# A change to a kernel

A Trainium2 kernel in raw Bass. Each change is traced through the code before it is run; then its result is given, and at the end why.

## The inputs

From the reference program:

~~~python
D_MODEL = 1024
BATCH = 1
SEQ = 512
DEPTH = 1
CHUNK = 64
MEM_LEN = 256
HEAD_DIM = 64
SB_HEADS = 8
SB_WIDTH = SB_HEADS * HEAD_DIM
POOL_WINDOWS = (2, 4, 8, 16)
POOL_GROUPS = 4
POOL_GROUP_DIM = 64
POOL_WIDTH = POOL_GROUPS * POOL_GROUP_DIM
X_HEADS = 4
X_WIDTH = X_HEADS * HEAD_DIM
N_BRANCH = 3
IN_COLS = 3 * SB_WIDTH + POOL_WIDTH + X_WIDTH + N_BRANCH * D_MODEL
Q_BLOCK = 128
N_GROUPS = 4
EXPERTS_PER_GROUP = 4
N_EXPERTS = N_GROUPS * EXPERTS_PER_GROUP
TOP_K = 2
EXPERT_FF = 512
EPS = 1e-6
kernel_name = "stickbreak_pool_memxattn_hiermoe_trunk"
_drawn_inputs = setup_inputs
def setup_inputs(seed: int = 0) -> dict:
    key = jax.random.key(seed)
    ks = jax.random.split(key, 24)
    f = jnp.float32
    L, D = DEPTH, D_MODEL
    def nrm(k, shape, fan_in):
        return jax.random.normal(k, shape, f) * (fan_in ** -0.5)
    def gain(k, shape):
        return 1.0 + 0.02 * jax.random.normal(k, shape, f)
    return {
        "x": jax.random.normal(ks[0], (BATCH, SEQ, D), f),
        "mem": jax.random.normal(ks[1], (BATCH, MEM_LEN, D), f),
        "norm_mix": gain(ks[2], (L, D)),
        "norm_mem": gain(ks[3], (L, D)),
        "w_in": nrm(ks[4], (L, D, IN_COLS), D),
        "w_pool": nrm(ks[5], (L, POOL_GROUPS, POOL_GROUP_DIM, POOL_GROUP_DIM), POOL_GROUP_DIM),
        "pool_scale": gain(ks[6], (L, POOL_WIDTH)),
        "w_kv_mem": nrm(ks[7], (L, D, 2 * X_WIDTH), D),
        "w_up_sb": nrm(ks[8], (L, SB_WIDTH, D), SB_WIDTH),
        "w_up_pool": nrm(ks[9], (L, POOL_WIDTH, D), POOL_WIDTH),
        "w_up_x": nrm(ks[10], (L, X_WIDTH, D), X_WIDTH),
        "w_out": nrm(ks[11], (L, D, D), D),
        "norm_ffn": gain(ks[12], (L, D)),
        "w_group": nrm(ks[13], (L, D, N_GROUPS), D),
        "b_group": 0.01 * jax.random.normal(ks[14], (L, N_GROUPS), f),
        "w_router": nrm(ks[15], (L, D, N_EXPERTS), D),
        "b_router": 0.01 * jax.random.normal(ks[16], (L, N_EXPERTS), f),
        "w_gate": nrm(ks[17], (L, N_EXPERTS, D, EXPERT_FF), D),
        "w_up": nrm(ks[18], (L, N_EXPERTS, D, EXPERT_FF), D),
        "w_down": nrm(ks[19], (L, N_EXPERTS, EXPERT_FF, D), EXPERT_FF),
        "norm_final": gain(ks[20], (D,)),
    }
def setup_inputs(seed=0):
    import zlib
    import numpy as np
    out = dict(_drawn_inputs(seed))
    spreads = {}
    factors = {'norm_mix': 2.848,
     'norm_mem': 8.0,
     'pool_scale': 11.289,
     'b_group': 35.248,
     'b_router': 52.688,
     'norm_final': 8.689,
     'norm_ffn': 8.0}
    for name, (base, spread) in spreads.items():
        noise = np.random.default_rng([zlib.crc32(name.encode()), seed]).standard_normal(out[name].shape)
        drawn = base * np.exp(spread * noise) if base else spread * noise
        out[name] = __import__('jax').numpy.asarray(drawn.astype(out[name].dtype))
    for name, factor in factors.items():
        out[name] = (out[name] * factor).astype(out[name].dtype)
    return out
~~~

## The kernel

This version passes the check below. Parts that the changes do not touch are left out, as marked.

~~~python
from contextlib import ExitStack
import concourse.bass as bass
from concourse import mybir
F32 = mybir.dt.float32
F32R = mybir.dt.float32r
BF16 = mybir.dt.bfloat16
I32 = mybir.dt.int32
U32 = mybir.dt.uint32
ALU = mybir.AluOpType
ACT = mybir.ActivationFunctionType
AX_X = mybir.AxisListType.X
P = 128
EPS = 1e-6
BIG = 1e30
NEG = -float(2 ** 100)
D = 1024
S = 512
MEM = 256
DH = 64
HEADS = 8
XHEADS = 4
SBW = 512
PW = 256
XW = 256
NG, EPG, NE, FF = 4, 4, 16, 512
KD = D // P
TB = S // P
MB = MEM // P
COL_K, COL_V, COL_U, COL_QX, COL_G = 512, 1024, 1536, 1792, 2048
SCALE = DH ** -0.5
OVER = (2 * S - 1) // P
TILES = NE + OVER
SLOT_TILES = TILES + 1
NO_ROW = 4 * S
CW = 2048
SPLIT = 3
RAW = 3
RAW_MOE = 12
RAW_OVER = 6
IN_FLIGHT = 4
FULL = 64
C_QX, C_U, C_KM, C_VM = 0, 1, 2, 3
C_V = (6, 9)
C_PAIR = (4, 5, 7, 8)
C_MERGE = 10
PER_DP = 6
C_OUT = C_MERGE + PER_DP * (KD // 2)
C_MOE = C_OUT + 4
PER_E = 6
C_OVER = C_MOE + PER_E * NE
DIRECT = 4
assert PER_DP % SPLIT == 0 and PER_E % SPLIT == 0 and RAW_MOE == 2 * PER_E and NE % 2 == 0
ZOFF = {0: 0, 1: 512, 3: 896, 2: 1024}
ZN = {sb: S - P * sb for sb in range(TB)}
ZW = 1280
def stage_map(base):
    at = {}
    o = base
    for name, size in (("const", 10080), ("ring_hi", 4 * CW * SPLIT), ("ring_lo", 4 * CW * SPLIT),
                       ("raw", 4 * CW * RAW), ("m", 98304), ("t", 30720)):
        at[name] = o
        o += size
    at["end"] = o
    return at
def build_trunk(nc, x, mem, norm_mix, norm_mem, w_in, w_pool, pool_scale, w_kv_mem, w_up_sb,
# ... lines 66 to 71 left out
    def sb(name, shape, dt, region, offset=None):
        size = 1
        for n in shape[1:]:
            size *= n
        size *= 2 if dt == BF16 else 4
        if offset is None:
            offset = cursor.get(region, 0)
            cursor[region] = offset + (size + 31) // 32 * 32
        return nc.alloc_sbuf_tensor_at(name, shape, dt, offset=at[region] + offset)
    KB = 1024
# ... lines 82 to 113 left out
    before = sb("before", [P, NE, NE], F32, "const")
# ... lines 115 to 216 left out
    SUM_PE, SUM_DVE = (1, 2), (0, 3)
    LAST_ORDER = (0, 3, 1, 2)
    w_diag = sb("w_diag", [P, len(SUM_PE), 2, P], F32, "t", 28 * KB)
    junk3 = sb("junk3", [P, D], F32, "m", 52 * KB)
    ps = nc.alloc_psum_tensor("ps", [P, 8 * 512], F32)
    def bank(b, n=1):
        return ps[:, 512 * b:512 * (b + n)]
    GATE_BANK = ((6, 7), (0, 1), (4, 5))
    def value_bank(m):
        return bank(7 if m < HEADS - 2 else m - 4)
    def sum_bank(t):
        return bank(2, 2) if t == SUM_PE[0] else bank(0, 2)
    def gate_pair(g):
        return bank(GATE_BANK[g][0], 2).rearrange("p (c t) -> p c t", c=2)
    h2_rows = nc.dram_tensor("h2_rows", [S, D], F32, kind="Internal").ap()
    y_rows = nc.dram_tensor("y_rows", [2 * S, D], F32, kind="Internal").ap()
    ctx = ExitStack()
    with ctx:
        sems = {}
        def sem(name):
            sems[name] = ctx.enter_context(nc.semaphore(name))
            return sems[name]
# ... lines 239 to 241 left out
        gain_in = sem("gain_in")
        mem_in = sem("mem_in")
        sp_free = sem("sp_free")
        x_in = [sem(f"x_in{t}") for t in range(TB)]
        small_in = sem("small_in")
        raw_full = [sem(f"raw_full{s}") for s in range(RAW_MOE)]
        hi_ready = sem("hi_ready")
        lo_ready = sem("lo_ready")
        chunk_used = sem("chunk_used")
        act_c = sem("act_c")
        dve_c = sem("dve_c")
        consts_r = sem("consts_r")
        ss_ready = sem("ss_ready")
        std_ready = sem("std_ready")
        xn_ready = sem("xn_ready")
        gains_ps = sem("gains_ps")
        gains_ready = sem("gains_ready")
        memT_ps = sem("memT_ps")
        memT_h = sem("memT_h")
        memT_l = sem("memT_l")
        hT_ps = sem("hT_ps")
        hT_h = sem("hT_h")
        hT_l = sem("hT_l")
        proj_h = sem("proj_h")
        proj_l = sem("proj_l")
        pool_d = sem("pool_d")
        pool_ps = sem("pool_ps")
        pool_h = sem("pool_h")
        pool_l = sem("pool_l")
        q_ps = sem("q_ps")
        qx_half = sem("qx_half")
        qx_lo_a = sem("qx_lo_a")
        v_ps = sem("v_ps")
        v_h = sem("v_h")
        v_l = sem("v_l")
        qk_h = sem("qk_h")
        qk_l = sem("qk_l")
        xs_ps = sem("xs_ps")
        xs_max = sem("xs_max")
        xs_exp = sem("xs_exp")
        xs_norm = sem("xs_norm")
        xt_ps = sem("xt_ps")
        xt_h = sem("xt_h")
        xt_l = sem("xt_l")
        xo_ps = sem("xo_ps")
        xo_x = sem("xo_x")
        xo_sum = sem("xo_sum")
        xo_h = sem("xo_h")
        xo_l = sem("xo_l")
        z_ps = sem("z_ps")
        z_ln = sem("z_ln")
        z_soft = sem("z_soft")
        soft_h = sem("soft_h")
        soft_l = sem("soft_l")
        tail_ps = sem("tail_ps")
        a_exp = sem("a_exp")
        a_h = sem("a_h")
        a_l = sem("a_l")
        av_ps = sem("av_ps")
        av_x = sem("av_x")
        av_sum = sem("av_sum")
        av_h = sem("av_h")
        av_l = sem("av_l")
        g_sig = sem("g_sig")
        b_used = sem("b_used")
        b_add = sem("b_add")
        mg_ready = sem("mg_ready")
        mg_h = sem("mg_h")
        mg_l = sem("mg_l")
        xres_in = sem("xres_in")
        x2_half = sem("x2_half")
        x2_ready = sem("x2_ready")
        o_ps = sem("o_ps")
        gffn_in = sem("gffn_in")
        gfin_in = sem("gfin_in")
        h2_ready = sem("h2_ready")
        x2T_ps = sem("x2T_ps")
        x2T_a = sem("x2T_a")
        x2T_v = sem("x2T_v")
        sq_a = sem("sq_a")
        ms_a = sem("ms_a")
        place_ready = sem("place_ready")
        wrg_ready = sem("wrg_ready")
        lg_ps = sem("lg_ps")
        r_max = sem("r_max")
        r_exp = sem("r_exp")
        onehot_ready = sem("onehot_ready")
        rank_ps = sem("rank_ps")
        route_ready = sem("route_ready")
        sel_ready = sem("sel_ready")
        rows_ps = sem("rows_ps")
        rows_ready = sem("rows_ready")
        h2_out = sem("h2_out")
        pool_free = sem("pool_free")
        xe_clear = sem("xe_clear")
        x_col_set = sem("x_col_set")
        y_col_set = sem("y_col_set")
        xe_in = [sem("xe_in0"), sem("xe_in1")]
        xe_ps = sem("xe_ps")
        xe_h = sem("xe_h")
        xe_l = sem("xe_l")
        silu_ready = sem("silu_ready")
        act_ready = sem("act_ready")
        at_ps = sem("at_ps")
        at_h = sem("at_h")
        at_l = sem("at_l")
        y_a = sem("y_a")
        y_v = sem("y_v")
        y_out = [sem("y_out0"), sem("y_out1")]
        ye_free = sem("ye_free")
        y_back = [[sem(f"y_back{t}_{r}") for r in range(2)] for t in range(TB)]
        over_done = sem("over_done")
        diag_ready = sem("diag_ready")
        sum_ps = sem("sum_ps")
        comb_ready = sem("comb_ready")
        res_ready = sem("res_ready")
        out_done = sem("out_done")
        block = ctx.enter_context(nc.Block())
        def raw_slot(c):
            c0 = c[0]
            if c0 < C_MOE:
                return raw_a[:, c0 % RAW, :], raw_full[c0 % RAW]
            s = (c0 - C_MOE) % RAW_MOE if c0 < C_OVER else (c0 - C_OVER) % RAW_OVER
            return raw_moe[s], raw_full[s]
        def raw_count(c):
            c0, i, per = c
            if c0 < C_MOE:
                n, ring = c0 // RAW + 1, RAW
            else:
                m = c0 - C_MOE if c0 < C_OVER else c0 - C_OVER
                ring = RAW_MOE if c0 < C_OVER else RAW_OVER
                s = m % ring
                n = (len(range(s, C_MOE, RAW)) if s < RAW else 0) + m // ring + 1
                if c0 >= C_OVER:
                    n += (C_OVER - C_MOE) // RAW_MOE
            return FULL * n if i is None else FULL * n + i * (FULL * (per // ring))
        def split_count(c, less=0):
            n = upto(c, less)
            return n - DIRECT if c[0] >= C_MOE + DIRECT else n
        def upto(c, less=0):
            c0, i, per = c
            n = c0 + 1 - less
            return n if i is None else n + i * per
        def split_hi(act, c, width=CW):
            buf, full = raw_slot(c)
            act.wait_ge(full, raw_count(c))
            if C_MOE + DIRECT <= c[0] < C_MOE + DIRECT + SPLIT and c[1] is None:
                act.wait_ge(chunk_used, C_MOE)
            elif c[0] >= SPLIT or c[1] is not None:
                act.wait_ge(chunk_used, upto(c, SPLIT))
            act.activation(ring_hi[:, c[0] % SPLIT, 0:width], buf[:, 0:width], ACT.Copy).then_inc(hi_ready, 1)
        def split_lo(dve, c, width=CW):
            buf, _ = raw_slot(c)
            s = c[0] % SPLIT
            dve.wait_ge(hi_ready, split_count(c))
            dve.tensor_tensor(ring_lo[:, s, 0:width], buf[:, 0:width],
                              ring_hi[:, s, 0:width].bitcast(F32), ALU.subtract).then_inc(lo_ready, 1)
        def K(c0, i=None, per=0):
            return (c0, i, per)
        def after(eng, c):
            eng.wait_ge(chunk_used, upto(c))
        def width_of(c0):
            if C_MERGE <= c0 < C_OUT:
                return (CW, CW, CW, CW // 2, CW // 4, CW // 4)[(c0 - C_MERGE) % PER_DP]
            return CW
        SUMMED = (0, 1, 3, 5, 7)
        def rows_of(t, r):
            return y_rows[2 * t * P:2 * (t + 1) * P, :].rearrange("(p r) d -> p r d", r=2)[:, r, :]
        def head_rows(h):
            return slice(DH * h, DH * h + DH)
        def stacked(st, h):
            return st[:, 2 * h:2 * h + 2, :].rearrange("p b d -> p (b d)")
        def blocks(ap):
            return ap.rearrange("p (r h d) -> p r h d", h=2, d=DH)
        def three(pe, out_ap, l_hi, l_lo, r_hi, r_lo, start, stop):
            pe.matmul(out_ap, l_hi, r_hi, start=start, stop=False, skip_group_check=True)
            pe.matmul(out_ap, l_hi, r_lo, start=False, stop=False, skip_group_check=True)
            return pe.matmul(out_ap, l_lo, r_hi, start=False, stop=stop, skip_group_check=True)
        @block.sync
        def _(sp):
            def load(c, pieces):
                buf, full = raw_slot(c)
                for (a, b, shape), src in pieces:
                    dst = buf[:, a:b].rearrange("p (k n) -> p k n", k=shape)
                    sp.dma_start(dst, src).then_inc(full, FULL // len(pieces))
            def rows(w, k0, k1, c0, c1):
                return w[k0 * P:k1 * P, c0:c1].rearrange("(k p) n -> p k n", p=P)
            win = w_in[0]
            wkv = w_kv_mem[0]
            for t in range(TB):
                sp.dma_start(xn[:, t, :], x[0, t * P:(t + 1) * P, :]).then_inc(x_in[t], 16)
            sp.dma_start(raw_a[:, 0, 0:1024].rearrange("p (k n) -> p k n", k=4),
                         rows(win, 0, 4, COL_QX, COL_QX + 256)).then_inc(qx_half, 16)
            load(K(C_QX), [((1024, CW, 4), rows(win, 4, KD, COL_QX, COL_QX + 256))])
            sp.dma_start(memn[:, :, :], mem[0].rearrange("(b p) d -> p b d", p=P)).then_inc(mem_in, 16)
            load(K(C_U), [((0, CW, KD), rows(win, 0, KD, COL_U, COL_U + 256))])
            load(K(C_KM), [((0, CW, KD), rows(wkv, 0, KD, 0, XW))])
            sp.wait_ge(lo_ready, C_VM - RAW + 1)
            load(K(C_VM), [((0, CW, KD), rows(wkv, 0, KD, XW, 2 * XW))])
            def load_pair(pr):
                sp.wait_ge(lo_ready, C_PAIR[pr] - RAW + 1)
                load(K(C_PAIR[pr]), [((0, 1024, KD), rows(win, 0, KD, pr * P, pr * P + P)),
                                     ((1024, 2048, KD), rows(win, 0, KD, COL_K + pr * P, COL_K + pr * P + P))])
            def load_v(half):
                sp.wait_ge(lo_ready, C_V[half] - RAW + 1)
                c0 = COL_V + 256 * half
                load(K(C_V[half]), [((0, CW, KD), rows(win, 0, KD, c0, c0 + 256))])
            load_pair(0)
            load_pair(1)
            load_v(0)
            load_pair(2)
            load_pair(3)
            load_v(1)
            with sp.Fori(0, KD // 2) as dp:
                branch_col = sp.snap(dp * 256)
                for g in range(3):
                    c = K(C_MERGE + g, dp, PER_DP)
                    sp.wait_ge(lo_ready, upto(c, RAW))
                    col = COL_G + g * D
                    load(c, [((0, CW, KD), win[:, bass.ds(dp * 256 + col, 256)].rearrange("(k p) n -> p k n", p=P))])
                for j, (w, kk) in enumerate(((w_up_sb, 4), (w_up_pool, 2), (w_up_x, 2))):
                    c = K(C_MERGE + 3 + j, dp, PER_DP)
                    sp.wait_ge(lo_ready, upto(c, RAW))
                    sp.sem_inc(sp_free, 1)
                    load(c, [((0, kk * 256, kk), w[0][:, bass.ds(branch_col, 256)].rearrange("(k p) n -> p k n", p=P))])
            for i in range(4):
                half, kh = divmod(i, 2)
                sp.wait_ge(lo_ready, C_OUT + i - RAW + 1)
                load(K(C_OUT + i), [((0, CW, 4), rows(w_out[0], 4 * kh, 4 * kh + 4, half * 512, half * 512 + 512))])
            def expert_in(c, i, e):
                k0 = 2 * i * P
                load(c, [((0, CW // 2, 2), w_gate[0, e, k0:k0 + 2 * P, :].rearrange("(k p) n -> p k n", p=P)),
                         ((CW // 2, CW, 2), w_up[0, e, k0:k0 + 2 * P, :].rearrange("(k p) n -> p k n", p=P))])
            def expert_out(c, i, e):
                k0 = 2 * i * P
                load(c, [((0, CW, 2), w_down[0, e, k0:k0 + 2 * P, :].rearrange("(k p) n -> p k n", p=P))])
            def in_flight(c):
                c = K(c[0] - IN_FLIGHT, c[1], c[2])
                sp.sem_inc(sp_free, 1)
                sp.wait_ge(raw_slot(c)[1], raw_count(c))
                sp.sem_inc(sp_free, 1)
            for i in range(4):
                if i < RAW:
                    last = max(c for c in range(C_MOE) if c % RAW == i)
                    sp.wait_ge(lo_ready, last + 1)
                else:
                    after(sp, K(C_OUT - 1))
                expert_in(K(C_MOE + i), i, 0)
            for i in range(4):
                if i == 3:
                    sp.wait_ge(lg_ps, TB)
                expert_in(K(C_MOE + 4 + i), i, 1)
            expert_out(K(C_MOE + 8), 0, 0)
            sp.wait_ge(h2_out, 16 * TB)
            expert_out(K(C_MOE + 9), 1, 0)
            def raw_free(c):
                if c[1] is None and c[0] - RAW_MOE < C_MOE + DIRECT:
                    after(sp, K(c[0] - RAW_MOE))
                else:
                    sp.wait_ge(lo_ready, split_count(c, RAW_MOE))
            for n in range(2):
                for i in range(4):
                    c = K(C_MOE + 10 + PER_E * n + i)
                    raw_free(c)
                    in_flight(c)
                    if n == 0 and i == 1:
                        sp.wait_ge(route_ready, 1)
                        sp.wait_ge(xe_in[1], 16)
                    expert_in(c, i, n + 2)
                for i in range(2):
                    c = K(C_MOE + 14 + PER_E * n + i)
                    raw_free(c)
                    in_flight(c)
                    expert_out(c, i, n + 1)
            with sp.Fori(0, NE // 2 - 2) as j:
                for n in range(2):
                    e = sp.snap(j * 2 + n)
                    for i in range(4):
                        c = K(C_MOE + 22 + PER_E * n + i, j, RAW_MOE)
                        raw_free(c)
                        in_flight(c)
                        expert_in(c, i, e + 4)
                    for i in range(2):
                        c = K(C_MOE + 26 + PER_E * n + i, j, RAW_MOE)
                        raw_free(c)
                        in_flight(c)
                        expert_out(c, i, e + 3)
            for i in range(2):
                c = K(C_OVER - 2 + i)
                raw_free(c)
                expert_out(c, i, NE - 1)
            n_over = sp.value_load(tab[0:1, 0:1], min_val=0, max_val=OVER)
            with sp.If(n_over > 0):
                with sp.Fori(0, OVER) as j:
                    with sp.If(n_over > j):
                        e = sp.value_load(tab[0:1, bass.ds(j + 1, 1)], min_val=0, max_val=NE - 1)
                        for i in range(4):
                            c = K(C_OVER + i, j, PER_E)
                            sp.wait_ge(lo_ready, split_count(c, RAW_OVER))
                            expert_in(c, i, e)
                        for i in range(2):
                            c = K(C_OVER + 4 + i, j, PER_E)
                            sp.wait_ge(lo_ready, split_count(c, RAW_OVER))
                            expert_out(c, i, e)
                    sp.nop()
                sp.wait_ge(over_done, 1)
            sp.nop()
            for b in range(2):
                sp.wait_ge(y_out[b], NE // 2 * 16)
            for t in LAST_ORDER:
                for r in range(2):
                    sp.dma_start(y_in[:, t, r, :], rows_of(t, r)).then_inc(y_back[t][r], 16)
            for i, t in enumerate(LAST_ORDER[:-1]):
                sp.wait_ge(res_ready, i + 1)
                sp.dma_start(out[0, t * P:(t + 1) * P, :], x2[:, t, :]).then_inc(out_done, 16)
            t = LAST_ORDER[-1]
            for half in range(2):
                part = slice(512 * half, 512 * half + 512)
                sp.wait_ge(res_ready, TB + half)
                sp.dma_start(out[0, t * P:(t + 1) * P, part], x2[:, t, part]).then_inc(out_done, 16)
            sp.wait_ge(out_done, 16 * (TB + 1))
        @block.gpsimd
        def _(pool):
            n_step = [0]
            def step(ins):
                n_step[0] += 1
                ins.then_inc(consts_mem, 1)
                pool.wait_ge(consts_mem, n_step[0])
            step(pool.memset(eps_c[:, :], EPS))
            step(pool.memset(three_halves[:, :], 1.5))
            step(pool.memset(ident[:, :], 0.0))
# ... lines 573 to 679 left out
            def root(cols, n):
                act.wait_ge(ss_ready, n)
                act.activation(std[:, cols], ss[:, cols], ACT.Sqrt, scale=1.0 / D, bias=eps_c[:, :]) \
                   .then_inc(std_ready, cols.stop - cols.start)
# ... lines 684 to 713 left out
            def proj_hi(c0, dst, src):
                after(act, K(c0))
                act.activation(dst, src, ACT.Copy).then_inc(proj_h, 1)
# ... lines 717 to 733 left out
            def qk_hi(n, b):
                if n % 2:
                    after(act, K(C_PAIR[n // 2]))
                else:
                    act.wait_ge(q_ps, n // 2 + 1)
                dst = (k_hi if n % 2 else q_hi)[:, n // 2 % 2, :]
                act.activation(dst, bank(b), ACT.Copy, scale=1.0 if n % 2 else SCALE).then_inc(qk_h, 1)
            def v_hi_part(i, b):
                if i % 2:
                    after(act, K(C_V[i // 2]))
                else:
                    act.wait_ge(v_ps, i // 2 + 1)
                for u in range(2):
                    ins = act.activation(v_st[:, 2 * (i % 2) + u, 2 * (i // 2):2 * (i // 2) + 2, 0:4:3, :],
                                         blocks(bank(b)[:, u * 256:u * 256 + 256]), ACT.Copy)
                ins.then_inc(v_h, 1)
            def cross_exp(r):
                act.wait_ge(xs_max, r + 1)
                for i in range(8):
                    ins = act.activation(probs[r][:, i, :], bank(4, 4)[:, i * MEM:(i + 1) * MEM], ACT.Exp,
                                         bias=nmx[:, r, i:i + 1], scale=SCALE, accum_out=den[:, r, i:i + 1])
                ins.then_inc(xs_exp, 1)
            def cross_t(r):
                act.wait_ge(xt_ps, r + 1)
                if r > 0:
                    act.wait_ge(xo_ps, r)
                act.activation(pT_hi[:, :, :], bank(4, 4), ACT.Copy).then_inc(xt_h, 1)
            def cross_x(r):
                act.wait_ge(xo_ps, r + 1)
                for h in range(2):
                    ins = act.activation(xaT_f[head_rows(h), r, :], bank(6 * r + h)[head_rows(1 - h), :], ACT.Copy)
                ins.then_inc(xo_x, 1)
            def value_x(m):
                act.wait_ge(av_ps, m + 1)
                act.activation(sbT_f[head_rows(m % 2), m // 2, :], value_bank(m)[head_rows(1 - m % 2), :],
                               ACT.Copy).then_inc(av_x, 1)
            def cross_o(r):
                act.wait_ge(xo_sum, r + 1)
                act.activation(xaT_hi[:, r, :], xaT_f[:, r, :], ACT.Copy).then_inc(xo_h, 1)
# ... lines 773 to 793 left out
            def scores(n):
                return bank(3 * (n % 2), 3)[:, 0:ZW]
            def magnitude(n):
                act.wait_ge(z_ps, n + 1)
                act.activation(soft[n % 2][:, :], scores(n), ACT.Abs).then_inc(act_c, 1)
            def logarithm(n):
                buf = soft[n % 2]
                act.wait_ge(act_c, 2 * n + 1)
                act.activation(buf[:, :], buf[:, :], ACT.Exp, scale=-1.0).then_inc(act_c, 1)
                act.wait_ge(act_c, 2 * n + 2)
                act.activation(buf[:, :], buf[:, :], ACT.Ln, bias=1.0).then_inc(z_ln, 1)
            def weigh(n):
                act.wait_ge(tail_ps, n + 1)
                if n >= 2:
                    act.wait_ge(av_ps, n - 1)
                act.activation(attn[n % 2][:, :], scores(n), ACT.Exp).then_inc(a_exp, 1)
            def value_hi(m):
                rows = head_rows(m % 2)
                act.wait_ge(av_sum, m + 1)
                act.activation(sbT_hi[rows, m // 2, :], sbT_f[rows, m // 2, :], ACT.Copy).then_inc(av_h, 1)
# ... lines 814 to 861 left out
            def square(t):
                act.wait_ge(x2_ready, t + 1)
                act.wait_ge(ss_ready, MB + TB + t)
                act.activation(h2[:, t, :], x2[:, t, :], ACT.Square, accum_out=ss[:, 8 + t:9 + t]).then_inc(ss_ready, 1)
                root(slice(8 + t, 9 + t), MB + TB + t + 1)
            def x2T_evacuate(t):
                act.wait_ge(x2T_ps, t + 1)
                act.activation(x2T[:, t, 0:4, :], bank(2 - 2 * (t % 2)), ACT.Copy)
                act.activation(x2T[:, t, 4:8, :], bank(3 - 2 * (t % 2)), ACT.Copy).then_inc(x2T_a, 1)
# ... lines 871 to 889 left out
            def xe_hi(n):
                for u in range(2):
                    act.wait_ge(xe_ps, 2 * n - 1 + u)
                    act.activation(xT_hi[:, 512 * u:512 * u + 512], bank(2 + u), ACT.Copy).then_inc(xe_h, 1)
            def silu(c):
                after(act, c)
                act.activation(silu_g[:, :], bank(0), ACT.Silu).then_inc(silu_ready, 1)
            def aT_h(n, hi=aT_hi):
                act.wait_ge(at_ps, n)
                act.activation(hi[:, :], bank(4), ACT.Copy).then_inc(at_h, 1)
            def y_half(c, b, free, yb=5):
                after(act, c)
                act.wait_ge(ye_free, free)
                act.activation(ye[b][:, 0:512], bank(yb), ACT.Copy).then_inc(y_a, 1)
# ... lines 904 to 973 left out
        def _(pe):
            def chunk(c):
                pe.wait_ge(lo_ready, split_count(c))
                s = c[0] % SPLIT
                return ring_hi[:, s, :], ring_lo[:, s, :]
# ... lines 979 to 989 left out
            def proj(b, wh, wl, o0, step, k0=0, k1=KD):
                for k in range(k0, k1):
                    o = o0 + k * step
                    ins = three(pe, bank(b), wh[:, o:o + P], wl[:, o:o + P], hT_hi[:, k, :], hT_lo[:, k, :],
                                k == 0, k == KD - 1)
                return ins
# ... lines 996 to 1048 left out
            def cross_transpose(r):
                pe.wait_ge(xs_norm, r + 1)
                for h in range(2):
                    for m in range(MB):
                        for t in range(TB):
                            ins = pe.transpose(bank(4 + 2 * h + m)[:, t * P:(t + 1) * P],
                                               probs[r][:, h * TB + t, m * P:(m + 1) * P], ident[:, :])
                ins.then_inc(xt_ps, 1)
# ... lines 1057 to 1067 left out
            def project_qk(n, b, k0=0, k1=KD):
                wh, wl = chunk(K(C_PAIR[n // 2]))
                ins = proj(b, wh, wl, 1024 * (n % 2), P, k0, k1)
                if k1 == KD:
                    ins.then_inc(chunk_used if n % 2 else q_ps, 1)
# ... lines 1073 to 1124 left out
            def tails(n):
                pe.wait_ge(soft_l, n + 1)
                zz = bank(3 * (n % 2), 3)
                for sbk in range(TB):
                    end = min(sbk + 2, TB) if n in SUMMED else TB
                    for jb in range(sbk, end):
                        o = ZOFF[sbk] + (jb - sbk) * P
                        j, w = ZOFF[jb], ZN[jb]
                        lhs = negtri if jb == sbk else negrest if n in SUMMED else negones
                        pe.matmul(zz[:, o:o + w], lhs[:, :], soft_hi[:, j:j + w], start=False, stop=False,
                                  skip_group_check=True)
# ... lines 1136 to 1177 left out
            def gate_half(g, c, d, dp, k0=0, k1=KD):
                wh, wl = chunk(K(C_MERGE + PER_DP * d + g, dp, PER_DP))
                return proj(GATE_BANK[g][c], wh, wl, c * P, 256, k0, k1)
            def gate(g, d, dp):
                gate_half(g, 0, d, dp)
                gate_half(g, 1, d, dp).then_inc(chunk_used, 1)
# ... lines 1184 to 1278 left out
            LG = (4, 5, 6, 5)
# ... lines 1280 to 1291 left out
            def rank_of(t, dst):
                for u in range(t + 1):
                    ins = pe.matmul(dst, (rank_tri if u == t else ones_b)[:, :], onehot_b[:, u, :], start=u == 0, stop=u == t)
                return ins
            def ranks_early():
                pe.wait_ge(onehot_ready, last)
                for t in range(last):
                    ins = rank_of(t, bank(4)[:, 32 + NE * t:32 + NE * t + NE])
                ins.then_inc(rank_ps, 1)
            def ranks_last():
                pe.wait_ge(onehot_ready, TB)
                rank_of(last, bank(5)[:, 96:96 + NE])
                for u in range(TB):
                    ins = pe.matmul(bank(5)[:, 96 + NE:96 + 2 * NE], ones_b[:, :], onehot_b[:, u, :],
                                    start=u == 0, stop=u == last)
                ins.then_inc(rank_ps, 1)
# ... lines 1308 to 1340 left out
            def rows_of_slots():
                for c in range(2 * TB):
                    if c % TB == 0:
                        pe.wait_ge(sel_ready, c // TB + 1)
                    pe.matmul(bank(6)[:, 0:SLOT_TILES], at_part[:, c, :], at_block[:, c, :], start=c == 0, stop=False)
                    ins = pe.matmul(bank(6)[:, 0:SLOT_TILES], at_part[:, c, :], at_row[:, c, :],
                                    start=False, stop=c == 2 * TB - 1)
                ins.then_inc(rows_ps, 1)
            def x_transpose(n, b, loads, read):
                pe.wait_ge(xe_in[b], loads * 16)
                if read is not None:
                    pe.wait_ge(xe_l, 2 * read)
                for k in range(KD):
                    ins = pe.transpose(bank(2, 2)[:, k * P:(k + 1) * P], xe[b][:, k * P:(k + 1) * P], ident[:, :])
                    if k % 4 == 3:
                        ins.then_inc(xe_ps, 1)
# ... lines 1357 to 1371 left out
            def a_transpose(n, read):
                pe.wait_ge(act_ready, n)
                if read is not None:
                    pe.wait_ge(at_l, read)
                for f in range(4):
                    ins = pe.transpose(bank(4)[:, f * P:(f + 1) * P], act_e[:, f * P:(f + 1) * P], ident[:, :])
                ins.then_inc(at_ps, 1)
# ... lines 1379 to 1471 left out
        def _(dve):
            n_link = [0]
            def link(ins):
                n_link[0] += 1
                ins.then_inc(dve_c, 1)
                dve.wait_ge(dve_c, n_link[0])
            def rsqrt(cols, n):
                dve.wait_ge(ss_ready, n)
                link(dve.tensor_scalar(ms[:, cols], ss[:, cols], 1.0 / D, EPS, ALU.mult, ALU.add))
                dve.wait_ge(std_ready, n)
                link(dve.reciprocal(rstd[:, cols], std[:, cols]))
                newton(cols)
# ... lines 1484 to 1502 left out
            def hT_low(k):
                dve.wait_ge(hT_h, k + 1)
                dve.scalar_tensor_tensor(hT_lo[:, k, :], bank(k), gains[:, k:k + 1],
                                         hT_hi[:, k, :].bitcast(F32), ALU.mult, ALU.subtract).then_inc(hT_l, 1)
# ... lines 1507 to 1518 left out
            def less(dst, src, hi):
                return dve.tensor_tensor(dst, src, hi.bitcast(F32), ALU.subtract)
            def flat(ap):
                return ap.rearrange("p a b -> p (a b)")
# ... lines 1523 to 1535 left out
            link(dve.memset(pool_b[:, :, 0:U0], 0.0))
            after(dve, K(C_U))
            dve.tensor_copy(pool_u[:, :, U0:], bank(2, 2).rearrange("p (c t) -> p c t", c=2)).then_inc(pool_d, 1)
            split_lo(dve, K(C_VM))
            split_lo(dve, K(C_PAIR[0]))
            dve.wait_ge(proj_h, 2)
            less(flat(km_lo[:, :, :]), bank(0), flat(km_hi[:, :, :])).then_inc(proj_l, 1)
            dve.wait_ge(pool_d, 1)
            def window(dst, src, rows, c, shift):
                link(dve.tensor_tensor(dst[rows, c, U0:], src[rows, c, U0:], src[rows, c, U0 - shift:U0 + S - shift], ALU.add))
            lo_r, hi_r, all_r = slice(0, DH), slice(DH, P), slice(0, P)
            sums = ((0, lo_r, 2), (0, hi_r, 4), (1, lo_r, 8), (1, hi_r, 16))
            window(pool_a, pool_u, all_r, 0, 1)
            window(pool_b, pool_a, hi_r, 0, 2)
            link(dve.tensor_copy(pool_a[hi_r, 0, U0:], pool_b[hi_r, 0, U0:]))
            window(pool_a, pool_u, all_r, 1, 1)
            window(pool_b, pool_a, all_r, 1, 2)
            window(pool_a, pool_b, all_r, 1, 4)
            window(pool_b, pool_a, hi_r, 1, 8)
            link(dve.tensor_copy(pool_a[hi_r, 1, U0:], pool_b[hi_r, 1, U0:]))
            dve.wait_ge(proj_h, 2 + MB)
            for m in range(MB):
                ins = less(vm_st[:, m, :, 1:3, :], blocks(bank(1)[:, m * XW:(m + 1) * XW]), vm_st[:, m, :, 0:4:3, :])
            ins.then_inc(proj_l, 1)
            def cross_max(r):
                dve.wait_ge(xs_ps, r + 1)
                link(dve.tensor_reduce(nmx[:, r, :], bank(4, 4).rearrange("p (i m) -> p i m", m=MEM), AX_X, ALU.max))
                dve.tensor_scalar(nmx[:, r, :], nmx[:, r, :], -SCALE, None, ALU.mult).then_inc(xs_max, 1)
            cross_max(0)
            dve.wait_ge(consts_ready, 1)
            for c, r, w in sums:
                link(dve.tensor_scalar(inv_n[r, c, :], pos[r, :], float(w), None, ALU.min))
            link(dve.reciprocal(inv_n[:, :, :], inv_n[:, :, :]))
            for c, r, w in sums:
                link(dve.tensor_tensor(pool_a[r, c, U0:U0 + 16], pool_a[r, c, U0:U0 + 16], inv_n[r, c, :], ALU.mult))
                link(dve.tensor_scalar(pool_a[r, c, U0 + 16:], pool_a[r, c, U0 + 16:], 1.0 / w, None, ALU.mult))
            dve.tensor_tensor(pool_a[:, :, U0:], pool_a[:, :, U0:], pool_u[:, :, U0:], ALU.subtract).then_inc(pool_d, 1)
            def qk_lo(n, b):
                dve.wait_ge(qk_h, n + 1)
                hi, lo = (k_hi, k_lo) if n % 2 else (q_hi, q_lo)
                dve.scalar_tensor_tensor(lo[:, n // 2 % 2, :], bank(b), 1.0 if n % 2 else SCALE,
                                         hi[:, n // 2 % 2, :].bitcast(F32), ALU.mult, ALU.subtract).then_inc(qk_l, 1)
            def v_lo_part(i, b):
                dve.wait_ge(v_h, i + 1)
                for u in range(2):
                    part = v_st[:, 2 * (i % 2) + u, 2 * (i // 2):2 * (i // 2) + 2, :, :]
                    ins = less(part[:, :, 1:3, :], blocks(bank(b)[:, u * 256:u * 256 + 256]), part[:, :, 0:4:3, :])
                ins.then_inc(v_l, 1)
            def cross_norm(r):
                dve.wait_ge(xs_exp, r + 1)
                link(dve.reciprocal(rden[:, r, :], den[:, r, :]))
                for i in range(8):
                    ins = dve.tensor_scalar(probs[r][:, i, :], probs[r][:, i, :], rden[:, r, i:i + 1], None, ALU.mult)
                ins.then_inc(xs_norm, 1)
            def cross_t(r):
                dve.wait_ge(xt_h, r + 1)
                less(flat(pT_lo[:, :, :]), bank(4, 4), flat(pT_hi[:, :, :])).then_inc(xt_l, 1)
            def cross_sum(r):
                dve.wait_ge(xo_x, r + 1)
                for h in range(2):
                    ins = dve.tensor_tensor(xaT_f[head_rows(h), r, :], bank(6 * r + h)[head_rows(h), :],
                                            xaT_f[head_rows(h), r, :], ALU.add)
                ins.then_inc(xo_sum, 1)
            def cross_o(r):
                dve.wait_ge(xo_h, r + 1)
                less(xaT_lo[:, r, :], xaT_f[:, r, :], xaT_hi[:, r, :]).then_inc(xo_l, 1)
            def value_sum(m):
                rows = head_rows(m % 2)
                dve.wait_ge(av_x, m + 1)
                dve.tensor_tensor(sbT_f[rows, m // 2, :], value_bank(m)[rows, :], sbT_f[rows, m // 2, :], ALU.add).then_inc(av_sum, 1)
            cross_norm(0)
            split_lo(dve, K(C_PAIR[1]))
            qk_lo(0, 2)
            qk_lo(1, 3)
            dve.wait_ge(pool_h, 2)
            for c in range(2):
                dve.scalar_tensor_tensor(plT_lo[:, c, :], bank(c), gains[:, 2 * KD + c:2 * KD + c + 1],
                                         plT_hi[:, c, :].bitcast(F32), ALU.mult, ALU.subtract).then_inc(pool_l, 1)
            cross_t(0)
            split_lo(dve, K(C_V[0]))
            qk_lo(2, 2)
            cross_sum(0)
            cross_max(1)
            cross_o(0)
            split_lo(dve, K(C_PAIR[2]))
            cross_norm(1)
            qk_lo(3, 3)
            v_lo_part(0, 0)
            split_lo(dve, K(C_PAIR[3]))
            cross_t(1)
            def softplus(n):
                dve.wait_ge(z_ln, n + 1)
                buf = soft[n % 2]
                ins = dve.scalar_tensor_tensor(buf[:, :], bank(3 * (n % 2), 3)[:, 0:ZW], 0.0, buf[:, :],
                                               ALU.max, ALU.add)
                if n in SUMMED:
                    link(ins)
                else:
                    ins.then_inc(z_soft, 1)
            def block_sums(n):
                buf = soft[n % 2]
                for sbk in (2, 1, 0):
                    more = buf[:, ZOFF[sbk] + P:ZOFF[sbk] + ZN[sbk]]
                    ins = dve.tensor_tensor(more, more, buf[:, ZOFF[sbk + 1]:ZOFF[sbk + 1] + ZN[sbk + 1]], ALU.add)
                    if sbk > 0:
                        link(ins)
                ins.then_inc(z_soft, 1)
            def soft_split(n):
                dve.wait_ge(z_soft, n + 1)
                if n > 0:
                    dve.wait_ge(tail_ps, n)
                dve.tensor_copy(soft_hi[:, :], soft[n % 2][:, :]).then_inc(soft_h, 1)
                dve.wait_ge(soft_h, n + 1)
                dve.tensor_tensor(soft_lo[n % 2][:, :], soft[n % 2][:, :], soft_hi[:, :].bitcast(F32),
                                  ALU.subtract).then_inc(soft_l, 1)
            def weight_hi(n):
                dve.wait_ge(a_exp, n + 1)
                if n >= 1:
                    dve.wait_ge(av_ps, n)
                dve.tensor_copy(attn_hi[:, :], attn[n % 2][:, :]).then_inc(a_h, 1)
            def weight_lo(n):
                dve.wait_ge(a_h, n + 1)
                dve.tensor_tensor(attn_lo[n % 2][:, :], attn[n % 2][:, :], attn_hi[:, :].bitcast(F32),
                                  ALU.subtract).then_inc(a_l, 1)
            def value_lo(m):
                rows = slice(DH * (m % 2), DH * (m % 2) + DH)
                dve.wait_ge(av_h, m + 1)
                less(sbT_lo[rows, m // 2, :], sbT_f[rows, m // 2, :], sbT_hi[rows, m // 2, :]).then_inc(av_l, 1)
            softplus(0)
            block_sums(0)
            v_lo_part(1, 3)
            cross_sum(1)
            soft_split(0)
            split_lo(dve, K(C_V[1]))
            cross_o(1)
            qk_lo(4, 6)
            softplus(1)
            block_sums(1)
            for p in range(HEADS // 2 - 1):
                a, b = 2 * p, 2 * p + 1
                soft_split(b)
                weight_hi(a)
                weight_lo(a)
                if p in (1, 2):
                    split_lo(dve, K(C_MERGE + p - 1))
                if p >= 1:
                    value_lo(a - 2)
                    value_lo(a - 1)
                if p == 0:
                    v_lo_part(2, 6)
                if p == 1:
                    qk_lo(6, 6)
                if p == 2:
                    v_lo_part(3, 6)
                weight_hi(b)
                value_sum(a)
                weight_lo(b)
                softplus(a + 2)
                soft_split(a + 2)
                value_sum(b)
                softplus(b + 2)
                if p == 0:
                    qk_lo(5, 6)
                if p == 1:
                    qk_lo(7, 6)
                block_sums(b + 2)
            a, b = HEADS - 2, HEADS - 1
            soft_split(b)
            weight_hi(a)
            weight_lo(a)
            value_lo(a - 2)
            value_lo(a - 1)
            weight_hi(b)
            weight_lo(b)
            dve.sem_inc(b_used, 3)
            value_sum(a)
            value_sum(b)
            value_lo(a)
            value_lo(b)
            with dve.Fori(0, KD // 2) as dp:
                for i in range(PER_DP):
                    split_lo(dve, K(C_MERGE + i + 2, dp, PER_DP), width_of(C_MERGE + (i + 2) % PER_DP))
                    if i >= 3:
                        j = i - 3
                        after(dve, K(C_MERGE + i, dp, PER_DP))
                        if j == 2:
                            dve.wait_ge(b_add, dp + 1)
                        dst = merged if j == 0 else branch
                        dve.tensor_tensor(dst[:, :, :], gate_pair(j), sig[:, j, :, :], ALU.mult).then_inc(b_used, 1)
                        if j > 0:
                            dve.wait_ge(b_used, dp * 3 + 3 + j + 1)
                        if j > 0:
                            dve.tensor_tensor(merged[:, :, :], merged[:, :, :], branch[:, :, :], ALU.add) \
                               .then_inc(b_add if j == 1 else mg_ready, 1)
                dve.wait_ge(mg_h, dp + 1)
                dve.tensor_tensor(mgT_lo[:, bass.ds(dp * 2, 2), :], merged[:, :, :],
                                  mgT_hi[:, bass.ds(dp * 2, 2), :].bitcast(F32), ALU.subtract).then_inc(mg_l, 1)
            split_lo(dve, K(C_OUT + 2))
            split_lo(dve, K(C_OUT + 3))
            link(dve.tensor_tensor(before[:, :, :], jm[:, :].unsqueeze(1).broadcast_to([P, NE, NE]),
                                   jm[:, :].unsqueeze(2).broadcast_to([P, NE, NE]), ALU.is_lt))
            link(dve.tensor_scalar(base_c[:, :], e128[:, :], -1.0, float((NE - 1) * P), ALU.mult, ALU.add))
            dve.wait_ge(xres_in, 16)
            after(dve, K(C_OUT + 1))
            for t in range(TB):
                dve.tensor_tensor(x2[:, t, 0:512], bank(t), x2[:, t, 0:512], ALU.add).then_inc(x2_half, 1)
            dve.wait_ge(small_in, 16 * 8)
            dve.tensor_tensor(wr[:, :, :], wr[:, :, :],
                              gains[:, 2 * KD + 2:3 * KD + 2].unsqueeze(2).broadcast_to([P, KD, NG + NE]),
                              ALU.mult).then_inc(wrg_ready, 1)
            dve.wait_ge(gffn_in, 16)
            lgw = NG + NE
            LG = (4, 5, 6, 5)
            last = TB - 1
            def x2_half_b(t):
                if t < last:
                    dve.wait_ge(o_ps, t + 1)
                else:
                    after(dve, K(C_OUT + 3))
                dve.wait_ge(x2_half, t + 1)
                dve.tensor_tensor(x2[:, t, 512:1024], bank(4 + t), x2[:, t, 512:1024], ALU.add).then_inc(x2_ready, 1)
            def normed(t):
                rsqrt(slice(8 + t, 9 + t), MB + TB + t + 1)
                dve.scalar_tensor_tensor(h2[:, t, :], x2[:, t, :], rstd[:, 8 + t:9 + t], gffn_bc[:, :],
                                         ALU.mult, ALU.mult).then_inc(h2_ready, 1)
            gsel = rt[0][:, :, 0:NG]
            rank = rt[1][:, :, :]
            m1, m2 = picked[:, 0, :, :], picked[:, 1, :, :]
            gmax, v1, v2 = sm[0:3]
            early = slice(0, last)
            def choose(t0, t1):
                n = t1 - t0
                for t in range(t0, t1):
                    dve.wait_ge(lg_ps, t + 1)
                    o = 0 if t < last else 64
                    ins = dve.scalar_tensor_tensor(lgs[:, t, :], bank(LG[t])[:, o:o + lgw], rstd[:, 8 + t:9 + t],
                                                   bias_bc[:, :], ALU.mult, ALU.add)
                link(ins)
                fours = lgs[:, t0:t1, :].rearrange("p t (g e) -> p (t g) e", e=4)
                other = fours.unsqueeze(2).broadcast_to([P, 5 * n, 4, 4])
                own = fours.unsqueeze(3).broadcast_to([P, 5 * n, 4, 4])
                won = beats[:, 5 * t0:5 * t1, :, :, :]
                dve.tensor_tensor(won[:, :, :, 0, :], other, own, ALU.is_ge)
                link(dve.tensor_tensor(won[:, :, :, 1, :], other, own, ALU.is_gt))
                flat_won = won.rearrange("p g i h j -> p g (i h j)")
                link(dve.tensor_tensor(flat_won, flat_won,
                                       ahead[:, :, :, :].rearrange("p i h j -> p (i h j)").unsqueeze(1)
                                       .broadcast_to([P, 5 * n, 32]), ALU.mult))
                link(dve.tensor_reduce(within[:, t0:t1, :].rearrange("p t e -> p (t e)"),
                                       won.rearrange("p g i h j -> p (g i) (h j)"), AX_X, ALU.add))
                link(dve.tensor_tensor(gsel[:, t0:t1, :], within[:, t0:t1, 0:NG],
                                       zero_f[:, 0:1].unsqueeze(1).broadcast_to([P, n, NG]), ALU.is_equal))
                for t in range(t0, t1):
                    ins = dve.scalar_tensor_tensor(onehot_b[:, t, :].rearrange("p (g e) -> p g e", g=NG),
                                                   within[:, t, NG:lgw].rearrange("p (g e) -> p g e", g=NG), 1.0,
                                                   gsel[:, t, :].unsqueeze(2).broadcast_to([P, NG, EPG]),
                                                   ALU.is_le, ALU.mult)
                ins.then_inc(onehot_ready, n)
                for t in range(t0, t1):
                    ins = dve.scalar_tensor_tensor(oh0[:, t:t + 1], within[:, t, NG:NG + 1], 1.0, gsel[:, t, 0:1],
                                                   ALU.is_le, ALU.mult)
                link(ins)
                link(dve.tensor_tensor(oh0[:, t0:t1], oh0[:, t0:t1], rstd[:, 8 + t0:8 + t1], ALU.mult))
            def pick(dst, nth):
                for t in range(TB):
                    ins = dve.scalar_tensor_tensor(dst[:, t, :].rearrange("p (g e) -> p g e", g=NG),
                                                   within[:, t, NG:lgw].rearrange("p (g e) -> p g e", g=NG), float(nth),
                                                   gsel[:, t, :].unsqueeze(2).broadcast_to([P, NG, EPG]),
                                                   ALU.is_equal, ALU.mult)
                return ins
            def place(t):
                dve.scalar_tensor_tensor(place_of[:, t, :], slot_no_f[:, :], rank[:, t, 0:1],
                                         oh0[:, t:t + 1].broadcast_to([P, P]), ALU.is_equal, ALU.mult).then_inc(place_ready, 1)
            def place_early():
                dve.wait_ge(rank_ps, 1)
                link(dve.tensor_copy(rank[:, early, :], bank(4)[:, 32:32 + NE * last].rearrange("p (t e) -> p t e", t=last)))
                for t in range(last):
                    place(t)
            def place_last():
                dve.wait_ge(rank_ps, 2)
                link(dve.tensor_copy(rank[:, last, :], bank(5)[:, 96:96 + NE]))
                place(last)
            x2_half_b(0)
            normed(0)
            x2_half_b(1)
            normed(1)
            x2_half_b(2)
            normed(2)
            dve.wait_ge(sq_a, 1)
            dve.tensor_scalar(ms[:, 6:7], ss[:, 6:7], 1.0 / D, EPS, ALU.mult, ALU.add).then_inc(ms_a, 1)
            choose(0, last)
            place_early()
            x2_half_b(3)
            dve.wait_ge(x2T_ps, TB + 1)
            dve.tensor_copy(x2T[:, last, 4:8, :], bank(1)).then_inc(x2T_v, 1)
            dve.wait_ge(ss_ready, MB + 2 * TB)
            dve.wait_ge(ms_a, 1)
            last_col = slice(11, 12)
            link(dve.scalar_tensor_tensor(ms[:, last_col], ss[:, last_col], 1.0 / D, ms[:, 6:7], ALU.mult, ALU.add))
            dve.wait_ge(std_ready, MB + 2 * TB)
            link(dve.reciprocal(rstd[:, last_col], std[:, last_col]))
            newton(last_col)
            choose(last, TB)
            place_last()
            def xe_lo(n):
                for u in range(2):
                    part = slice(512 * u, 512 * u + 512)
                    dve.wait_ge(xe_h, 2 * n - 1 + u)
                    dve.tensor_tensor(xT_lo[:, part], bank(2 + u), xT_hi[:, part].bitcast(F32), ALU.subtract).then_inc(xe_l, 1)
            n_tok = bank(5)[:, 96 + NE:96 + 2 * NE]
            past, slot = (r[:, :, :] for r in rt[2:4])
            extra, obase, base1, incl = (rt[4][:, i, :] for i in range(4))
            table = rt[5][:, 0, :]
            bc = lambda v: v.unsqueeze(1).broadcast_to([P, TB, NE])
            dve.tensor_tensor(slot, rank, bc(e128[:, :]), ALU.add)
            link(dve.scalar_tensor_tensor(extra, n_tok, float(P), ones_f[:, :], ALU.is_gt, ALU.mult))
            for m in range(2, TB):
                link(dve.scalar_tensor_tensor(extra, n_tok, float(m * P), extra, ALU.is_gt, ALU.add))
            link(dve.tensor_tensor(ex_before[:, :, :], before[:, :, :],
                                   extra.unsqueeze(1).broadcast_to([P, NE, NE]), ALU.mult))
            link(dve.tensor_reduce(obase, ex_before[:, :, :], AX_X, ALU.add))
            link(dve.scalar_tensor_tensor(base1, obase, float(P), base_c[:, :], ALU.mult, ALU.add))
            link(dve.scalar_tensor_tensor(past, rank, float(P), bc(base1), ALU.is_ge, ALU.mult))
            dve.wait_ge(xe_ps, 2)
            for k in range(4, KD):
                ins = dve.tensor_scalar(xT_f[:, k * P:(k + 1) * P], bank(3)[:, (k - 4) * P:(k - 3) * P],
                                        gains[:, 2 * KD + 2 + k:2 * KD + 3 + k], None, ALU.mult)
            ins.then_inc(xe_l, 2)
            dve.scalar_tensor_tensor(h2[:, last, :], x2[:, last, :], rstd[:, 11:12], gffn_bc[:, :],
                                     ALU.mult, ALU.mult).then_inc(h2_ready, 1)
            pick(m1, 0)
# ... lines 1867 to 1912 left out
            def gated(n):
                dve.wait_ge(silu_ready, n)
                dve.tensor_tensor(act_e[:, :], bank(1), silu_g[:, :], ALU.mult).then_inc(act_ready, 1)
            def aT_l(n, lo=aT_lo, hi=aT_hi):
                dve.wait_ge(at_h, n)
                dve.tensor_tensor(lo[:, :], bank(4), hi[:, :].bitcast(F32), ALU.subtract).then_inc(at_l, 1)
            def y_half(c, b, free, yb=5):
                after(dve, c)
                dve.wait_ge(ye_free, free)
                dve.tensor_copy(ye[b][:, 512:1024], bank(yb + 1)).then_inc(y_v, 1)
# ... lines 1923 to 1976 left out
            def combine(t):
                dve.wait_ge(y_back[t][0], 16)
                link(dve.scalar_tensor_tensor(x2[:, t, :], y_in[:, t, 0, :], wts[:, 0, t:t + 1], x2[:, t, :],
                                              ALU.mult, ALU.add))
                dve.wait_ge(y_back[t][1], 16)
                dve.scalar_tensor_tensor(x2[:, t, :], y_in[:, t, 1, :], wts[:, 1, t:t + 1], x2[:, t, :],
                                         ALU.mult, ALU.add).then_inc(comb_ready, 1)
# ... lines 1984 to 1998 left out
_INS = ["x", "mem", "norm_mix", "norm_mem", "w_in", "w_pool", "pool_scale", "w_kv_mem", "w_up_sb", "w_up_pool",
        "w_up_x", "w_out", "norm_ffn", "w_group", "b_group", "w_router", "b_router", "w_gate", "w_up", "w_down",
        "norm_final"]
def kernel(**inputs):
# ... lines 2003 to 2007 left out
    for name in _INS:
        a = np.ascontiguousarray(inputs[name])
        arrays[f"in_{name}"] = a
        args.append(nc.dram_tensor(f"in_{name}", a.shape, mybir.dt.from_np(a.dtype), kind="ExternalInput").ap())
    args.append(nc.dram_tensor("out_0", (1, S, D), F32, kind="ExternalOutput").ap())
# ... lines 2013 to 2016 left out
~~~

## The check

Each version is built for the chip and then run in the instruction-level simulator with its race detector on. The run must end, and the outputs must be finite and agree with the reference within bounds. A version can fail by a data race, a semaphore race, a deadlock, NaN or inf, wrong values, a read of memory that it has not written, or a refusal by the build. The simulator fills memory that was never written with NaN and refuses most reads of bytes that still belong to an earlier tile.

## Change 1, to the kernel above

~~~diff
--- before.py
+++ after.py
@@ -404,7 +404,7 @@
             if C_MERGE <= c0 < C_OUT:
                 return (CW, CW, CW, CW // 2, CW // 4, CW // 4)[(c0 - C_MERGE) % PER_DP]
             return CW
-        SUMMED = (0, 1, 3, 5, 7)
+        SUMMED = (0, 1)
         def rows_of(t, r):
             return y_rows[2 * t * P:2 * (t + 1) * P, :].rearrange("(p r) d -> p r d", r=2)[:, r, :]
         def head_rows(h):
@@ -1698,7 +1698,8 @@
                     qk_lo(5, 6)
                 if p == 1:
                     qk_lo(7, 6)
-                block_sums(b + 2)
+                if b + 2 in SUMMED:
+                    block_sums(b + 2)
             a, b = HEADS - 2, HEADS - 1
             soft_split(b)
             weight_hi(a)
~~~

### Trace

1. Hunk one: `SUMMED = (0, 1)` replaces `(0, 1, 3, 5, 7)`. The printed readers are `softplus` on DVE (link or `z_soft`) and `tails` on PE (`end` and `lhs`). It concerns heads 3, 5, 7, `soft[1]`, semaphores `z_soft` and `dve_c`, and PSUM banks 3 to 5. Hunk two: `block_sums(b + 2)` in the pair loop gains the guard `if b + 2 in SUMMED`. Here b + 2 is 3, 5, 7, so the call is never made in that loop. The calls `block_sums(0)` and `block_sums(1)` before it are unguarded and stay.

2. Does `z_soft` still get exactly one increment per head? Heads 0 and 1: `softplus` takes `link(ins)`, and `block_sums` ends in `ins.then_inc(z_soft, 1)`, giving 1 and 2. p=0: `softplus(2)` increments to 3, and `soft_split(2)` waits for 3. `softplus(3)` now takes the else branch and increments to 4; no `block_sums(3)` follows. p=1: `soft_split(3)` waits for 4; `softplus(4)` gives 5, `soft_split(4)` waits for 5, `softplus(5)` gives 6. p=2: `soft_split(5)` waits for 6, `softplus(6)` gives 7, `soft_split(6)` waits for 7, `softplus(7)` gives 8. Then `soft_split(7)` waits for 8. Both the guard and `softplus` test the same tuple, so neither a double nor a missing increment arises.

3. The removed instructions carried links: one in `softplus` and two in `block_sums` per odd head from 3 on. Is the `dve_c` numbering upset? `n_link[0] += 1` counts at build time and waits on that same number, so later links shift together. The printed loop around this is a Python `for`, so no register-driven repeat is involved.

4. Did those link waits also protect a same-engine dependency? The Trainium skill warns that DRAIN alone does not make a Vector read-after-write safe. `softplus(3)` writes `soft[1]`; its next reader is `soft_split(3)`, behind `dve.wait_ge(z_soft, n + 1)`, an increment attached to the writer. At p=0 the new neighbour is `qk_lo(5, 6)`, which reads bank 6 and `k_hi` behind `qk_h` and writes `k_lo`; it does not touch `soft`. At p=1 it is `qk_lo(7, 6)`, likewise. At p=0 and p=1, `soft_split(b)` comes next at the following trip; at p=2 it follows the loop directly. In each case its wait covers the write.

5. Other data near the removed waits: `value_sum(b)` writes `sbT_f`, and its readers are `value_hi` behind `av_sum` and `value_lo` behind `av_h`. `soft_split(n)` rewrites `soft_hi` after `dve.wait_ge(tail_ps, n)`; the tails of head n-1 had waited on `soft_l`, which follows the old DVE read. `weight_hi(n)` rewrites `attn_hi` after `av_ps`. None of these leans on the dropped links.

6. Can ACT overwrite `soft[1]` for head 5 while DVE still reads head 3? `magnitude(5)` waits on `z_ps` for 6. The scores of head 5 reuse banks 3 to 5, whose previous reader is `weigh(3)`, after `tail_ps`, after `soft_l` of head 3. The line placing the wait before these scores is left out, but the diff does not alter it, and the dropped `block_sums` sat before `soft_l`, not after it.

7. Do the PE sums match what DVE now delivers? For head 3, `soft[1]` holds unsummed blocks. `end = TB`, and `lhs` is `negtri` for jb == sbk, else `negones`. sbk=0: jb=0..3 at o = 0, 128, 256, 384, widths 512, 384, 256, 128, all ending at 512. sbk=1: o = 512, 640, 768, ending at 896. sbk=2: o = 1024, 1152, ending at 1280. sbk=3: o = 896, w=128, ending at 1024. No matmul crosses a bank edge (512, 1024). Every later block contributes its full sum, which is the unsummed form.

8. For heads 0 and 1 the summed form remains on both sides: DVE adds later blocks, and PE takes `negtri` on the own block plus `negrest` on the next. Heads 2, 4 and 6 already exercise the unsummed path in PSUM banks 0 to 2; bank base 3 for odd heads has the same internal offsets.

9. Is `tails` fully visible? Its remaining lines, the low part and the `tail_ps` increment, are left out, so nothing is claimed about them; the printed part selects by `n in SUMMED`, with no parity.

10. Are new operands introduced? `negones` is the same operand the unsummed heads use; head 2 reads it before head 3. No space changes. The extra matmuls only lengthen PE work before `tail_ps`; no wait is added, so no cycle appears.

11. No fault emerges. The riskiest new access is `soft_split(3)` reading `soft[1]` straight from `softplus(3)`, closed by `dve.wait_ge(z_soft, n + 1)`. The forecast is a pass, with the unseen half of `tails` as the residual doubt.

Verdict before the run: it passes the check (chance of passing: 94 in 100).

### Result

The version passed the check.

## Why change 1 passed

A near version failed with a data race:

~~~text
RaceCondition: Single-core race (core 0)
READ(soft1_142) without proper synchronization with prior op WRITE(soft1_142) which is DVE instruction #156, but this READ is only synchronized with DVE instructions through #153.
Prior Instruction I-4728 : DVE TensorScalarPtr wait:S[z_ln]>=4 out=[dt.float32@soft1_142_set:[[1280, 128], [1, 1280]]] in=[dt.float32@ps_set+1536:[[4096, 128], [1, 1280]], 0, dt.float32@soft1_142_set:[[1280, 128], [1, 1280]]] op0=AluOpType.max reverse0=False op1=AluOpType.add reverse1=False apply_transpose=False is_tensor_scalar_addr=False is_scalar_tensor_tensor=True is_tensor_tensor_scan=False negate_second_output=False  update:S[z_soft]++1
[cut]
~~~

From that version to this one:

~~~diff
--- before.py
+++ after.py
@@ -1699,5 +1699,6 @@
                 if p == 1:
                     qk_lo(7, 6)
-                block_sums(b + 2)
+                if b + 2 in SUMMED:
+                    block_sums(b + 2)
             a, b = HEADS - 2, HEADS - 1
             soft_split(b)
~~~

The easy place to break is the hand-over of `soft[1]` for heads 3, 5 and 7. With `SUMMED = (0, 1)`, `softplus(3)` takes `ins.then_inc(z_soft, 1)` instead of `link(ins)`, so nothing holds the DVE until that write completes.

The near version still called `block_sums(b + 2)` there. Its write `I-4728` waits for `z_ln>=4`, which is head 3, and updates `z_soft`: the unlinked branch. The reader is cut from the message. It is likely the first `dve.tensor_tensor(more, more, ...)` of `block_sums(3)`, which has no wait of its own, matching "only synchronized with DVE instructions through #153" against write #156.

`if b + 2 in SUMMED:` removes that reader. The next reader of `soft[1]` is then `soft_split(3)`, behind `dve.wait_ge(z_soft, n + 1)`, a wait for 4, which `softplus(3)` supplies. In the kernel before the change, 3 stood in `SUMMED`, so `link(ins)` protected the same call.

The deciding rule comes from the message and the Trainium skill's Vector page: a same-engine read after write on the Vector engine needs a wait or an explicit drain, since the DRAIN after each op does not make it safe.

The guard also keeps the `z_soft` count at one per head and, by code, the sums right: `tails` uses `negones` for head 3, which expects unsummed blocks. In the near version both would go wrong too (not run).

The trace in hindsight. The forecast was right. Step 4 decided it: it asked whether the removed links guarded a same-engine dependency and closed that with `dve.wait_ge(z_soft, n + 1)`. Steps 2 and 7 close the increment count and the values; their numbers recount correctly (4 for head 3, 8 for head 7; block ends at 512, 896, 1280 and 1024). Step 6 leaned partly on the left-out wait before the scores of head 5, and step 9 marked the unseen half of `tails`. The pass settles both for the simulator on this kernel; neither has been run on a chip.

To carry over. When a flag moves a completion signal from the last in-place operation to an earlier one, check that every in-place follow-up is skipped by the same flag. Otherwise it reads the result with no wait, even on the same Vector queue.
